# A change to a kernel

A Trainium2 kernel in raw Bass. Each change is traced through the code before it is run; then its result is given, and at the end why.

## The inputs

From the reference program:

~~~python
D_MODEL = 1024
BATCH = 1
SEQ = 256
DEPTH = 2
HEAD_DIM = 64
HGRN_WIDTH = D_MODEL // 4
HGRN_HEADS = HGRN_WIDTH // HEAD_DIM
HGRN_KEY_DIM = HEAD_DIM
HGRN_VAL_DIM = HEAD_DIM
HGRN_KEY_WIDTH = HGRN_HEADS * HGRN_KEY_DIM
HGRN_CHUNK = 64
ATTN_WIDTH = 3 * D_MODEL // 8
ATTN_HEADS = ATTN_WIDTH // HEAD_DIM
DILATED_PAIRS = ((128, 1), (512, 4), (2048, 16))
ATTN_BLOCK = 128
NUM_BUCKETS = 32
MAX_DISTANCE = 2048
SSM_WIDTH = D_MODEL - HGRN_WIDTH - ATTN_WIDTH
SSM_HEADS = SSM_WIDTH // HEAD_DIM
SSM_GROUPS = 2
SSM_STATE = 128
SSM_CONV = 4
SSM_CHUNK = 64
SSM_CONV_CH = SSM_WIDTH + 2 * SSM_GROUPS * SSM_STATE
MIX_WIDTH = HGRN_WIDTH + ATTN_WIDTH + SSM_WIDTH
IN_SIZES = (HGRN_KEY_WIDTH, HGRN_KEY_WIDTH, HGRN_WIDTH, HGRN_WIDTH, ATTN_WIDTH, ATTN_WIDTH, ATTN_WIDTH, SSM_WIDTH, SSM_CONV_CH, SSM_HEADS)
IN_COLS = 2 * HGRN_KEY_WIDTH + 2 * HGRN_WIDTH + 3 * ATTN_WIDTH + SSM_WIDTH + SSM_CONV_CH + SSM_HEADS
PEER_HEADS = 8
PEER_NKEYS = 128
PEER_DKEY = 128
def setup_inputs(seed=0):
    out = dict(first_inputs(seed))
    for name, value in second_inputs(seed + 1).items():
        if name != "x":
            out[name + "_2"] = value
    return out
def setup_inputs(seed=0):
    import zlib
    import numpy as np
    out = dict(_drawn_inputs(seed))
    spreads = {}
    factors = {'hgrn_norm_w': 5.056,
     'q_norm_w': 8.0,
     'k_norm_w': 8.0,
     'rel_bias': 2.783,
     'ssm_d': 4.402,
     'ffn_norm_w': 8.0,
     'ret_gn_2': 8.0,
     'sg_ln_2': 8.0,
     'norm_xa_2': 8.0,
     'norm_mem_2': 8.0,
     'norm_ffn_2': 3.745,
     'final_norm_2': 2.852}
    for name, (base, spread) in spreads.items():
        noise = np.random.default_rng([zlib.crc32(name.encode()), seed]).standard_normal(out[name].shape)
        drawn = base * np.exp(spread * noise) if base else spread * noise
        out[name] = jnp.asarray(drawn.astype(out[name].dtype))
    for name, factor in factors.items():
        out[name] = (out[name] * factor).astype(out[name].dtype)
    return out
~~~

## The kernel

This version passes the check below. Parts that the changes do not touch are left out, as marked.

~~~python
from collections import defaultdict
from contextlib import ExitStack, contextmanager
import numpy as np
import concourse.bass as bass
from concourse import mybir
ALU = mybir.AluOpType
ACT = mybir.ActivationFunctionType
AX = mybir.AxisListType
F32 = mybir.dt.float32
F32R = mybir.dt.float32r
U32 = mybir.dt.uint32
BF16 = mybir.dt.bfloat16
I32 = mybir.dt.int32
P = 128
T = 256
D = 1024
TT = T // P
KD = D // P
# ... lines 19 to 38 left out
GROUP = 8
# ... lines 40 to 43 left out
STAGES = 4
# ... lines 45 to 49 left out
LEAD = HELD // 2 - 2
GATE_SPLIT = [LEAD, LEAD + 1]
# ... lines 52 to 54 left out
LEAD_SPLIT = [1, 2, 3, 5, 6, 8, 9, 10, 12, 13]
LEAD_LOADS = [2, 0, 1, 3, 5, 4, 6, 7, 8, 9, 10, 12, 11, 13, *GATE_SPLIT]
# ... lines 57 to 66 left out
OUT_SLOTS = 3
HELD_SLOTS = 4
# ... lines 69 to 73 left out
HYBRID_BLOCKS = [
    ("w_in", 0, KD, 0, 512), ("w_in", 0, KD, 512, 256), ("w_in", 0, KD, 768, 512), ("w_in", 0, KD, 1280, 512),
    ("w_in", 0, KD, 2560, 512), ("w_in", 0, KD, 3072, 390), ("w_in", 0, KD, 1792, 512), ("w_in", 0, KD, 2304, 256),
    ("w_out", 0, KD, 0, 512), ("w_out", 0, KD, 512, 512),
    ("peer_w_query", 0, KD, 0, 512), ("peer_w_query", 0, KD, 512, 512),
# ... lines 79 to 85 left out
HI_SLOTS, RAW_SLOTS, CHUNK_SIZE = 4, 8, 1024
# ... lines 87 to 143 left out
for _name, _n in [("attn_norm", KD), ("ffn_norm", KD), ("mix_norm", KD), ("q_norm", 1), ("k_norm", 1),
# ... lines 145 to 148 left out
for _name, _n in [("norm_mix", KD), ("norm_xa", KD), ("norm_mem", KD), ("norm_ffn", KD), ("ret_gn", 4),
# ... lines 150 to 159 left out
    def __init__(self, before=None):
# ... lines 161 to 274 left out
def build(nc, dram, out, steps):
    ctx = ExitStack()
    with ctx:
        def sb(name, shape, dt=F32):
            return ctx.enter_context(nc.sbuf_tensor(name, shape, dt))
        for name in ("vector", "scalar", "tensor", "pool", *(f"dma_w{n}" for n in range(RAW_SLOTS)), "dma_down0", "dma_down1", "dma_up0",
                     "dma_up1", "dma_start", "dma_const", "dma_params", "dma_bias_out", "dma_bias_in", "dma_out", "dma_spill", "dma_front0", "dma_front1", "dma_back", *(f"dma_late{n}" for n in range(STAGES))):
            steps.semaphores[name] = ctx.enter_context(nc.semaphore(name))
        X = sb("x_res", [P, TT, D])
        with nc.sbuf_tensor("h_t", [P, KD, T], F32) as HT:
            pass
        HT_LO = sb("h_t_lo", [P, KD, T], F32R)
        with nc.sbuf_tensor("ring_lo", [P, RAW_SLOTS, CHUNK_SIZE], F32R) as RAW_LO:
            pass
        RING = sb("ring", [P, 2, 4096])
        RAW = RING[:, :, :].rearrange("p a (b n) -> p (a b) n", n=CHUNK_SIZE)
        COMMON = sb("common_sb", [P, N_COMMON])
        with nc.sbuf_tensor("hot_second0", [P, GROUP, 2, P], F32R) as HOT2_EVEN:
            pass
        with nc.sbuf_tensor("h_t_expert", [P, KD, T], F32R) as HT_EXPERT:
            pass
        PHASE = sb("phase_sb", [P, max(N_PHASE_CONST, KD * T)])
        HPAR = sb("hybrid_params", [P, N_HYBRID])
        LB = sb("lower", [P, 16])
        STAT = sb("stat", [P, 128])
        with nc.sbuf_tensor("one_hot", [P, 3072], F32) as ONE:
            pass
        with nc.sbuf_tensor("hot_first", [P, 2, GROUP, P], F32R) as HOT1, \
                nc.sbuf_tensor("hot_mask", [P, GROUP, P], BF16) as MASK:
            pass
        with nc.sbuf_tensor("out_hi", [P, OUT_SLOTS, D], F32R) as OUT_HI:
            pass
        with ExitStack() as second:
            second.enter_context(nc.sbuf_tensor("before_ya", [P, 3 * 512], F32))
            YA_HI = second.enter_context(nc.sbuf_tensor("ya_hi", [P, 2, T], F32R))
        GELU = sb("gelu", [P, 2, 512])
        COEF_HI, COEF_LO = sb("coef_hi", [P, 2, 512], F32R), sb("coef_lo", [P, 2, 512], F32R)
        KEYS = sb("keys", [P, P])
        with nc.sbuf_tensor("out_lo", [P, OUT_SLOTS, D], F32R) as OUT_LO:
            pass
        HOT2_ODD = sb("hot_second1", [P, GROUP, 2, P], F32R)
        with nc.sbuf_tensor("hk_first", [P, T], F32) as HK_FIRST, nc.sbuf_tensor("hk_second", [P, T, 2], BF16) as HK_SECOND, \
                nc.sbuf_tensor("gate_parts", [P, T, 2], F32R) as PARTS:
            pass
        sb("parts_room", [P, 4 * T])
        HOT2 = (HOT2_EVEN, HOT2_ODD)
        with nc.sbuf_tensor("arena", [P, 32768 + STAGES * GROUP * 64], F32) as ARENA:
            pass
        with ExitStack() as second:
            def over(name, shape, dt=F32R):
                return second.enter_context(nc.sbuf_tensor(name, shape, dt))
            BRANCH_LO = over("branch_lo", [P, KD, T])
            over("before_mem", [P, N_SPAR], F32)
            MT_HI, MT_LO = over("mt_hi", [P, KD, T]), over("mt_lo", [P, KD, T])
            over("before_w", [P, 2 * KD * T], F32)
            W_HI = over("w_hi", [P, HI_SLOTS, CHUNK_SIZE])
            FF_HI, FF_LO = over("ff_hi", [P, KF, T]), over("ff_lo", [P, KF, T])
            over("before_branch", [P, 4112], F32)
            BRANCH_HI = over("branch_hi", [P, 6, T])
        sb("arena_gates", [P, GATES])
# ... lines 335 to 341 stand in the diff
        with nc.sbuf_tensor("held_hi", [P, HELD_SLOTS, 512], F32R) as HELD_HI:
            pass
        with nc.sbuf_tensor("gate_hi1", [P, D], F32R) as GATE_HI1, nc.sbuf_tensor("gate_hi2", [P, D], F32R) as GATE_HI2:
            pass
        HT_HI = sb("h_t_hi", [P, KD, T], F32R)
        NUMBERS = sb("numbers", [P, P], BF16)
        PS = ctx.enter_context(nc.psum_tensor("ps", [P, 8, 512], F32))
        IDENT, FLIP = COMMON[:, 0:P], COMMON[:, P:2 * P]
        ONES = LB[:, 4:5]
        IOTA, IOTA16 = COMMON[:, 2 * P:3 * P], COMMON[:, 3 * P:3 * P + 16]
        bias_rows = nc.dram_tensor("bias_rows", [AT_HEADS, REL], F32, kind="Internal").ap()
        bias_full = nc.dram_tensor("bias_full", [P, AT_HEADS * (T + P)], F32, kind="Internal").ap()
        late_gates = nc.dram_tensor("late_gates", [P, T * 64], F32, kind="Internal").ap()
        mem_next = nc.dram_tensor("mem_next", [P, KD * T], F32, kind="Internal").ap()
        def carve(start, *sizes):
            pieces = []
            for n in sizes:
                pieces.append(ARENA[:, start:start + n])
                start += n
            assert start <= 32768, start
            return pieces, start
        def split(ap, pattern, **sizes):
            return ap.rearrange(pattern, **sizes)
        (SCR_,), after_scr = carve(0, TT * D)
        SCR = split(SCR_, "p (t d) -> p t d", t=TT)
        (HQ, FS, HV, KEY, QKN, U, XB, XC), score_at = carve(
            after_scr, 2 * T, 2 * T, TT * HG_W, 2 * T, TT * 768, TT * 1792, CONV_TILES * (T + 3), CONV_TILES * T)
        HQ, FS, KEY = (split(a, "p (c t) -> p c t", c=2) for a in (HQ, FS, KEY))
        HV, QKN, U = (split(a, "p (t n) -> p t n", t=TT) for a in (HV, QKN, U))
        XB, XC = (split(a, "p (c t) -> p c t", c=CONV_TILES) for a in (XB, XC))
        (SCORE, PT, XDT, XSK, SZ), mix_at = carve(score_at, AT_HEADS * (T + P), AT_HEADS * 3 * P, *[TT * SS_W] * 3)
        PT = split(PT, "p (h k t) -> p h k t", h=AT_HEADS, k=3)
        QKSQ = score_at + AT_HEADS * (T + P)
        heads_at = mix_at + TT * D + AT_HEADS * (T + P) + 6 * T + T + TT * 64 + AT_HEADS * T + 6 * T
        QKSQ, HEADS, HEADS_SQ = (ARENA[:, a:a + n] for a, n in ((QKSQ, 1536), (heads_at, 512), (heads_at + 512, 512)))
        XDT, XSK, SZ = (split(a, "p (t n) -> p t n", t=TT) for a in (XDT, XSK, SZ))
        decayed, end = carve(score_at + AT_HEADS * (T + P), *[2 * T] * 8)
        assert end <= mix_at
        W128, W64 = (split(a, "p (c n s) -> p c n s", c=2, s=CHUNK) for a in decayed[0:2])
        LOGF = decayed[0]
        DECAYED = {span: decayed[2 + n] for n, span in enumerate(SPANS)}
        (MIX, BIAS, DT, DC, CD, HANK, QKT, SUM, RISE, GRAM, CROSS, RESET, DIAGONAL, ROOT), _ = carve(
            mix_at, TT * D, AT_HEADS * (T + P), 6 * T, T, TT * 64, AT_HEADS * T, 6 * T, 2 * T, 2 * T, 4 * T, 2 * T, 2 * T,
            TT * P, T)
        MIX = split(MIX, "p (t d) -> p t d", t=TT)
        DT = split(DT, "p (k t) -> p k t", k=6)
        CD = split(CD, "p (t n) -> p t n", t=TT)
        HANK = split(HANK, "p (h i) -> p h i", h=AT_HEADS)
        QKT = split(QKT, "p (c t) -> p c t", c=6)
        SCORE1, BIAS1 = (split(a[:, 0:AT_HEADS * T], "p (h s) -> p h s", h=AT_HEADS) for a in (SCORE, BIAS))
        SCORE0, BIAS0 = (split(a[:, AT_HEADS * T:], "p (h s) -> p h s", h=AT_HEADS) for a in (SCORE, BIAS))
# ... lines 393 to 416 left out
        (SPAR, _, MT, MK, MV, _, Z3, YA, QKVG, ZG, GT, MER, QKR, QKT2, DM, MEMW), _ = carve(
            after_scr, N_SPAR, KD * T, KD * T, KD * T, TT * D, HI_SLOTS * CHUNK_SIZE, N_Z3, 2 * T, TT * 1536,
            TT * 512, TT * 3 * D, TT * D, TT * 512, 4 * T, 4 * (T + P), DEPTH * KD)
# ... lines 420 to 423 left out
        QX, SX, PTX = QKVG[:, 0:KD * T], GT[:, 0:TT * 4 * T], GT[:, TT * 4 * T:2 * TT * 4 * T]
        ABC, RT, R = DM[:, 0:4 * T], SCR_[:, 2 * T:6 * T], QKR
        MEMX, MV, MER = (split(a, "p (t n) -> p t n", t=TT) for a in (MEMX, MV, MER))
        MT, MK, MEM_NEXT, QX = (split(a, "p (k t) -> p k t", k=KD) for a in (MT, MK, MEM_NEXT, QX))
# ... lines 428 to 461 left out
            k, w = front_shape(j)
            return of[:, 4 * (j % 2) + n, 0:k * w].rearrange("p (k w) -> p k w", w=w)
        def front_hi(j, n):
            slot = FRONT.index((j, n)) % FRONT_SLOTS
            k, w = front_shape(j)
            return (OUT_LO, OUT_HI)[slot // 3][:, slot % 3, 0:k * w].rearrange("p (k w) -> p k w", w=w)
        def split_block(sp, l, j, n):
            before = next((i for i in range(j - 2, -1, -2) if (i, n) in FRONT), None)
            if before is not None:
                sp.e.wait_ge(*sp.at(f"h{before}c{n}_mm"))
            name, _, _, c0, w = HYBRID_BLOCKS[j]
            k, cols, slot = front_shape(j)[0], COLUMNS[name], 4 * (j % 2) + n
            ap = bass.AP(tensor=dram[name].tensor, offset=l * (D * cols) + k * n * P * cols + c0,
                         ap=[[cols, P], [P * cols, k], [1, w]])
            sp.e.dma_start(front_raw(j, n, RAW), ap).then_inc(*sp.count(f"h{j}c{n}_in", f"dma_w{slot}"))
        def front_high(a, *chunks):
            for j, n in chunks:
                g = FRONT.index((j, n))
                a.e.wait_ge(*a.at(f"h{j}c{n}_in"))
                if g >= FRONT_SLOTS:
                    a.e.wait_ge(*a.at("h{}c{}_mm".format(*FRONT[g - FRONT_SLOTS])))
                a.e.activation(front_hi(j, n), front_raw(j, n, RAW), ACT.Copy).then_inc(*a.count(f"h{j}c{n}_hi"))
        def front_low(v, *chunks):
            for j, n in chunks:
                v.e.wait_ge(*v.at(f"h{j}c{n}_hi"))
                v.e.tensor_tensor(front_raw(j, n, RAW_LO), front_raw(j, n, RAW), front_hi(j, n).bitcast(F32), ALU.subtract) \
                    .then_inc(*v.count(f"h{j}c{n}_lo"))
        def front_chunk(pe, j, n, tag, x, free=()):
            k, w = front_shape(j)
            pe.e.wait_ge(*pe.at(f"l1{k * n // 4}{tag}" if tag[0] == "@" else f"{tag}_l1{k * n // 4}"))
            pe.e.wait_ge(*pe.at(f"h{j}c{n}_lo"))
            for name in free:
                pe.e.wait_ge(*pe.at(name))
            hi, lo = front_hi(j, n), front_raw(j, n, RAW_LO)
            last = KD // k - 1
            if j in (0, 4, 5, 10, 11):
                for c in range(-(-w // P)):
                    cw = min(P, w - c * P)
                    for kc in range(k):
                        for i, (y, z) in enumerate(((hi, x[0]), (hi, x[1]), (lo, x[0]))):
                            m = pe.e.matmul(PS[0:cw, 2 * (j % 2) + c // 2, (c % 2) * T:(c % 2 + 1) * T],
                                            y[:, kc, c * P:c * P + cw], z[:, k * n + kc, :],
                                            start=n == 0 and c % 2 == 0 and kc == 0 and i == 0,
                                            stop=n == last and kc == k - 1 and i == 2, skip_group_check=True)
            else:
                for t in range(TT):
                    o = slice(t * P, (t + 1) * P)
                    for kc in range(k):
                        for i, (z, y) in enumerate(((x[0], hi), (x[0], lo), (x[1], hi))):
                            m = pe.e.matmul(PS[:, 2 * (j % 2) + t, 0:w], z[:, k * n + kc, o], y[:, kc, :],
                                            start=n == 0 and kc == 0 and i == 0, stop=n == last and kc == k - 1 and i == 2)
            m.then_inc(*pe.count(f"h{j}c{n}_mm"))
# ... lines 514 to 524 stand in the diff
            n = 2 * LEAD_SPLIT.index(b) + j - LEAD_SLOTS
            return f"act_half{LEAD_SPLIT[n // 2]}{n % 2}" if n >= 0 else "h11_mm"
        def lead_raw(b, j, of):
            slot, part = LEAD_PLACE[b]
            return of[:, 4 * slot + 2 * part + j, :]
        def lead_high(a, b, js=(0, 1)):
            a.e.wait_ge(*a.at(f"down_in{b}"))
            for j in js:
                a.e.wait_ge(*a.at(lead_slot_free(b, j)))
                a.e.activation(lead_slot(b, j), lead_raw(b, j, RAW), ACT.Copy).then_inc(*a.count(f"lead_hi{b}{j}"))
        def lead_low(e, b, j):
            e.e.wait_ge(*e.at(f"lead_hi{b}{j}"))
            e.e.tensor_tensor(lead_raw(b, j, RAW_LO), lead_raw(b, j, RAW), lead_slot(b, j).bitcast(F32), ALU.subtract) \
                .then_inc(*e.count(f"lead_lo{b}{j}"))
        def lead_lows(p, sort):
            p.e.wait_ge(*p.at(sort))
            for b, j in LOWS[sort]:
                lead_low(p, b, j)
        def place_taken(b):
            users = [i for i in LOADS[:LOADS.index(b)] if LEAD_PLACE[i] == LEAD_PLACE[b]]
            slot, part = LEAD_PLACE[b]
            return f"act_mm{users[-1]}" if users else f"h{10 + slot}c{2 * part + 1}_mm"
        def held_block(sp, b, l):
            slot, part = LEAD_PLACE[b]
            ap = bass.AP(tensor=dram["peer_down"].tensor, offset=l * (NKEYS * NKEYS * D) + b * (2 * P * D),
                         ap=[[D, P], [P * D, 2], [1, D]])
            view = RING[:, slot, 2 * D * part:2 * D * (part + 1)].rearrange("p (j n) -> p j n", j=2)
            sp.e.dma_start(view, ap).then_inc(*sp.count(f"down_in{b}", f"dma_{'up' if part else 'down'}{slot}"))
        def peer_block(sp, which, b, slot, l, name=None):
            n = 2 * D
            if which == "down":
                ap = bass.AP(tensor=dram["peer_down"].tensor, offset=l * (NKEYS * NKEYS * D) + b * (2 * P * D),
                             ap=[[D, P], [P * D, 2], [1, D]])
                view = RING[:, slot, 0:n].rearrange("p (j n) -> p j n", j=2)
            else:
                ap = bass.AP(tensor=dram["peer_up"].tensor, offset=l * (NKEYS * NKEYS * D) + b * (2 * D),
                             ap=[[NKEYS * D, P], [1, n]])
                view = RING[:, slot, n:2 * n]
            sp.e.dma_start(view, ap).then_inc(*sp.count(name, f"dma_{which}{slot}"))
        def late_stage(n):
            return 32768 + (n % STAGES if n >= STAGES else n - STAGES) * GROUP * 64
        def gates_of(s):
            early, late = s * FEW * 64, late_stage(s // 2) + s % 2 * FEW * 64
            whole = ARENA[:, early:early + 1]
            return bass.AP(tensor=whole.tensor, offset=whole.offset,
                           ap=[whole.ap[0], [late - early, 2], [64, FEW], [1, 64]])
        def gate_sums(s, part):
            bank = GATE_BANKS[s % 3]
            sums = PS[:, bank:bank + 2, :].rearrange("p b (j i n) -> p (b j) i n", i=2, n=P)
            return sums[:, :, part, :].rearrange("p k (h n) -> p h k n", h=2)
        def raw(which, slot):
            return RING[:, slot, 0:2 * D] if which == "down" else RING[:, slot, 2 * D:4 * D]
# ... lines 577 to 679 left out
        def hybrid_pool(p):
            for l in p.layers("hybrid", DEPTH):
# ... lines 682 to 707 left out
                else:
                    p.e.dma_start(KEYS[:, 0:KD], bass.AP(tensor=dram["second_par"].tensor, offset=SECOND_PARAMS["norm_mix"][0],
                                                         ap=[[N_SECOND, P], [1, KD]])) \
                        .then_inc(*p.count(f"params@in{DEPTH}", "dma_params"))
        def hybrid_scalar(a, l):
# ... lines 713 to 819 left out
            taps(EARLY, "h4_ev")
            front_high(a, (5, 3))
            a.e.wait_ge(*a.at("hg_ms"))
            a.e.activation(STAT[:, 120:128], STAT[:, 112:120], ACT.Sqrt).then_inc(*a.count("hg_sd"))
            front_high(a, (6, 0), (6, 1), (6, 2), (6, 3))
            a.e.wait_ge(*a.at("at_max"))
            for h in range(AT_HEADS):
                for t, s in ((0, SCORE0), (1, SCORE1)):
                    c = t * AT_HEADS + h
                    a.e.activation(s[:, h, :], s[:, h, :], ACT.Exp, bias=STAT[:, c:c + 1],
                                   accum_out=STAT[:, 12 + c:13 + c]) \
                        .then_inc(*a.count(f"at_exp{h}" if t else None))
            taps(LATE, "h5_ev")
            a.e.wait_ge(*a.at("dt_neg"))
            a.e.activation(DT[0:SS_HEADS, 3, :], DT[0:SS_HEADS, 2, :], ACT.Exp).then_inc(*a.count())
            a.e.activation(STAT[0:SS_HEADS, 56:57], hpar("a_log")[0:SS_HEADS], ACT.Exp).then_inc(*a.count())
            a.e.wait_ge(*a.mine())
            a.e.activation(DT[0:SS_HEADS, 3, :], DT[0:SS_HEADS, 3, :], ACT.Ln, bias=1.0).then_inc(*a.count("dt_log"))
            for n in range(5):
                a.e.wait_ge(*a.at(f"pt{n}"))
                w = min(4, 18 - 4 * n) * P
                a.e.activation(PT.rearrange("p h k t -> p (h k t)")[:, n * 512:n * 512 + w], PS[:, PROB_BANKS[n], 0:w],
                               ACT.Copy).then_inc(*a.count(f"pt{n}_ev"))
            front_high(a, (7, 0), (7, 1))
            a.e.wait_ge(*a.at("conv"))
            for c in range(CONV_TILES):
                a.e.activation(XC[:, c, :], XC[:, c, :], ACT.Silu, bias=hpar("conv_b", c, c + 1)) \
                    .then_inc(*a.count(f"xc{c}"))
            tokens_out(6)
            for g in (1, 0):
                a.e.wait_ge(*a.at(f"dec{g}"))
                a.e.activation(DEC[:, 3 * g:3 * g + 3, :], DEC[:, 3 * g:3 * g + 3, :], ACT.Exp).then_inc(*a.count(f"dec_exp{g}"))
            front_high(a, (8, 0), (8, 1))
            tokens_out(7)
            a.e.wait_ge(*a.mine())
            a.e.activation(SZ, U[:, :, 1408:1792], ACT.Silu).then_inc(*a.count("z_silu"))
            root_table(a)
            norm_high(a, "mx", PIECES[:2])
            front_high(a, (9, 0), (9, 1))
            a.e.wait_ge(*a.at("ss_ms"))
            a.e.activation(STAT[:, 24:28], STAT[:, 16:20], ACT.Sqrt).then_inc(*a.count("ss_sd"))
            front_high(a, (8, 2), (8, 3))
            norm_high(a, "mx", PIECES[2:])
            front_high(a, (9, 2), (9, 3))
            front_high(a, (10, 0))
            query_squares(8)
            norm_high(a, "n2", PIECES[:2])
            front_high(a, (10, 1), (11, 0))
            query_squares(9)
            norm_high(a, "n2", PIECES[2:])
            norm_root(a, "n2")
# ... lines 871 to 876 stand in the diff
                    to = SC[:, t, :, :].rearrange("p (h c) n -> p h c n", c=2)[:, 4 * (b % 2):4 * (b % 2) + 4, b // 2, :]
                    a.e.activation(to, PS[:, 4 - 4 * t + b, :].rearrange("p (h n) -> p h n", h=4), ACT.Copy) \
                        .then_inc(*a.count(f"key_ev{t}" if b == 3 else None))
                if t == 0:
                    lead_high(a, LEAD_SPLIT[0])
            def act_out(b):
                a.e.wait_ge(*a.at(f"act_mm{b}"))
                a.e.activation(act_of(b), PS[:, act_bank(b), :], ACT.Gelu_apprx_tanh).then_inc(*a.count(f"act_ev{b}"))
            lead_high(a, LEAD_SPLIT[1])
            for b in range(LEAD):
                if b in LEAD_SPLIT and b not in LEAD_SPLIT[-2:]:
                    lead_high(a, LEAD_SPLIT[LEAD_SPLIT.index(b) + 2])
                if b == LEAD - 2:
                    lead_high(a, LEAD)
                if b == LEAD - 1:
                    lead_high(a, LEAD + 1, (0,))
                act_out(b)
                if b == LEAD - 3:
                    a.e.wait_ge(*a.at("best_off"))
                    a.e.activation(BESTV, OFF, ACT.Exp).then_inc(*a.count("best_exp"))
            def hot_high(n):
                a.e.wait_ge(*a.at(f"mask{n}"))
                if n >= 2:
                    a.e.wait_ge(*a.at(f"sum{2 * n - 3}"))
                for j in range(GROUP):
                    at = n * GROUP + j
                    a.e.activation(HOT2[n % 2][:, j, 0, :], MASK[:, j, :], ACT.Copy,
                                   scale=PARTS[:, at, 0:1].bitcast(F32)) \
                        .then_inc(*a.count(f"hot_high{n}" if j == GROUP - 1 else None))
            def gates_high(s):
                if s // 2 >= STAGES and s % 2 == 0:
                    a.e.wait_ge(*a.at(f"late_out{s // 2 - STAGES}"))
                a.e.wait_ge(*a.at(f"sum{s}"))
                a.e.activation(gates_of(s), gate_sums(s, 0), ACT.Copy).then_inc(*a.count(f"high{s}"))
            def acts_out(s):
                for b in range(LEAD, HELD):
                    if (QUARTER[s - 1] if s else -1) < 4 * (b - LEAD) + 3 <= QUARTER[s]:
                        act_out(b)
            for n in range(GROUPS_OF_TOKENS + 1):
# ... lines 916 to 922 stand in the diff
                if n == 0:
                    acts_out(0)
                if n:
                    gates_high(2 * n - 2)
                    if n > 1:
                        acts_out(2 * n - 2)
            gates_high(SUMS - 1)
            for b in range(LEAD, HELD):
                if 4 * (b - LEAD) + 3 > QUARTER[SUMS - 2]:
                    act_out(b)
            def high(which, slot, name):
                to = DOWN_HI if which == "down" else UP_HI
                a.e.activation(to[:, slot, :], raw(which, slot), ACT.Copy).then_inc(*a.count(name))
            def up_high(b, j):
                a.e.wait_ge(*a.at(f"up_in{b}{j}" if b >= 2 else f"up_in{b}"))
                if SPLIT.index(b) < 2:
                    a.e.wait_ge(*a.at(f"sum{SUMS - 1}"))
                if 2 * SPLIT.index(b) + j >= OUT_SLOTS:
                    a.e.wait_ge(*a.at(out_slot_free(b, j)))
                a.e.activation(OUT_HI[:, out_slot(b, j), :], up_raw(b, j), ACT.Copy).then_inc(*a.count(f"up_hi{b}{j}"))
            for b in range(HELD):
                if b < STAGES:
                    a.e.wait_ge(*a.at(f"late_out{GROUPS_OF_TOKENS - STAGES + b}"))
                if b + 1 in SPLIT:
                    up_high(b + 1, 0)
                    a.e.wait_ge(*a.at(f"fold{b + 1}"))
                    if SPLIT.index(b + 1) >= HELD_SLOTS:
                        a.e.wait_ge(*a.at(f"out_mm{SPLIT[SPLIT.index(b + 1) - HELD_SLOTS]}1"))
                    a.e.activation(held_slot(b + 1), act_of(b + 1), ACT.Copy).then_inc(*a.count(f"held_hi{b + 1}"))
                    up_high(b + 1, 1)
                if b == HELD - 10:
                    a.e.activation(HT_EXPERT[:, :, :], HT[:, :, :], ACT.Copy).then_inc(*a.count("ht_hi"))
                if b in (HELD - 7, HELD - 4):
                    slot = int(b == HELD - 4)
                    a.e.wait_ge(*a.at("out_mm151"))
                    a.e.wait_ge(*a.at(f"down_in{HELD + slot}"))
                    high("down", slot, f"down_hi_first{slot}")
            a.e.wait_ge(*a.at("up_first0"))
            a.e.wait_ge(*a.at(f"out_mm{HELD - 5}1"))
            high("up", 0, "up_hi_first")
            def gelu(b, name):
                a.e.activation(GELU[:, b, :], PS[:, 4 + b, :], ACT.Gelu_apprx_tanh).then_inc(*a.count(name))
            def coef_high(b, name):
                a.e.activation(COEF_HI[:, b, :], GELU[:, b, :], ACT.Copy).then_inc(*a.count(name))
            a.e.wait_ge(*a.at("act_in_first"))
            with a.loop("peer", BLOCKS // 4 - 1):
                a.e.wait_ge(*a.at("act_in0", back=1))
                a.e.wait_ge(*a.at("coef_lo0", back=1))
                gelu(0, "gelu0")
                a.e.wait_ge(*a.at("down0"))
                high("down", 0, "down_hi0")
                a.e.wait_ge(*a.at("coef0"))
# ... lines 975 to 1004 left out
        def hybrid_tensor(pe, l):
# ... lines 1006 to 1198 left out
                    if t == 0 and h == PEER_HEADS // 2:
                        pe.e.wait_ge(*pe.at("h11_ev"))
                    for c in range(2):
                        r = 64 * c
                        m = pe.e.matmul(PS[:, 4 - 4 * t + 2 * c + h // 4, (h % 4) * P:(h % 4 + 1) * P],
                                        PQ[r:r + 64, h, t * P:(t + 1) * P], KEYS[r:r + 64, :], start=True, stop=True)
                m.then_inc(*pe.count(f"key_mm{t}"))
            def out_half(b, coefficients, j, first):
                for t in range(TT):
                    for half in range(2):
                        at = 2 * D + j * D + half * 512
                        m = pe.e.matmul(PS[:, 2 * t + half, :], coefficients[:, t * P:(t + 1) * P],
                                        RING[:, b, at:at + 512], start=first, stop=False, skip_group_check=True)
                return m
            def sums(s):
                n, bank = s // 2, GATE_BANKS[s % 3]
                if s % 2 == 0:
                    pe.e.wait_ge(*pe.at(f"hot_low{n}"))
                    pe.e.wait_ge(*pe.at(f"hot_high{n}"))
                if s >= 3:
                    pe.e.wait_ge(*pe.at(f"low{s - 3}"))
                for j in range(FEW):
                    k, at = s % 2 * FEW + j, j % 2 * T
                    m = pe.e.matmul(PS[:, bank + j // 2, at:at + T], HOT1[:, n % 2, k, :],
                                    HOT2[n % 2][:, k, :, :].rearrange("p i n -> p (i n)"), start=True, stop=True)
                m.then_inc(*pe.count(f"sum{s}"))
            def act_quarter(b, q):
                if q == 0:
                    pe.e.wait_ge(*pe.at(f"down_in{b}"))
                    pe.e.wait_ge(*pe.at("key_ev0" if b < 2 else f"act_ev{b - 2}"))
                j, first = divmod(q, 2)
                for kc in range(4 * first, 4 * first + 4):
                    m = pe.e.matmul(PS[:, act_bank(b), j * T:(j + 1) * T],
                                    lead_raw(b, j, RAW)[:, kc * P:(kc + 1) * P], HT[:, kc, :],
                                    start=kc == 0, stop=kc == KD - 1)
                if q == 3:
                    m.then_inc(*pe.count(f"act_mm{b}"))
            def passes_quarter(b, q):
                j, first = divmod(q, 2)
                if q == 0:
                    pe.e.wait_ge(*pe.at("key_ev0" if b < 2 else f"act_ev{b - 2}"))
                if first == 0:
                    pe.e.wait_ge(*pe.at(f"lead_lo{b}{j}"))
                hi, lo = lead_slot(b, j), lead_raw(b, j, RAW_LO)
                for kc in range(4 * first, 4 * first + 4):
                    o = slice(kc * P, (kc + 1) * P)
                    for n, (w, x) in enumerate(((hi, LEAD_X_HI), (hi, LEAD_X_LO), (lo, LEAD_X_HI))):
                        m = pe.e.matmul(PS[:, act_bank(b), j * T:(j + 1) * T], w[:, o], x[:, kc, :],
                                        start=kc == 0 and n == 0, stop=kc == KD - 1 and n == 2)
                if first:
                    m.then_inc(*pe.count(f"act_half{b}{j}"))
# ... lines 1250 to 1261 stand in the diff
            for b in range(2):
                pe.e.wait_ge(*pe.at(f"act_ev{b}"))
            pe.e.wait_ge(*pe.at("hkr"))
            for t in range(TT):
                for c in range(3):
                    m = pe.e.transpose(PS[:, t, c * P:(c + 1) * P], HKR[:, t, c, :], IDENT)
                m.then_inc(*pe.count(f"hk_t{t}"))
            for n in range(4 * (HELD - LEAD)):
                act_part(LEAD + n // 4, n % 4)
                for s in range(SUMS):
                    if QUARTER[s] == n:
                        sums(s)
            for b in range(HELD):
                for j in range(2):
                    if b in SPLIT:
                        pe.e.wait_ge(*pe.at(f"held_lo{b}"))
                        pe.e.wait_ge(*pe.at(f"up_lo{b}{j}"))
                        for t in range(TT):
                            o = slice(j * T + t * P, j * T + (t + 1) * P)
                            hi, lo = held_slot(b)[:, o], HELD_LO[:, b, o]
                            for half in range(2):
                                c = slice(half * 512, (half + 1) * 512)
                                w_hi, w_lo = OUT_HI[:, out_slot(b, j), c], OUT_LO[:, out_slot(b, j), c]
                                for x, w in ((hi, w_hi), (hi, w_lo), (lo, w_hi)):
                                    m = pe.e.matmul(PS[:, 2 * t + half, :], x, w, start=False, stop=False,
                                                    skip_group_check=True)
                    else:
                        pe.e.wait_ge(*pe.at(f"fold{b}"))
                        pe.e.wait_ge(*pe.at(f"up_in{b}{j}" if b >= 2 else f"up_in{b}"))
                        m = out_half(b % 2, act_of(b)[:, j * T:(j + 1) * T], j, b == 0 and j == 0)
                    m.then_inc(*pe.count(f"out_mm{b}{j}"))
            def act_in_parts(b):
                for j in range(2):
                    for kc in range(KD):
                        o = slice(j * D + kc * P, j * D + (kc + 1) * P)
                        passes = ((DOWN_HI, HT_EXPERT), (DOWN_HI, HT_LO), (DOWN_LO, HT_EXPERT))
                        for n, (w, x) in enumerate(passes):
                            m = pe.e.matmul(PS[:, 4 + b, j * T:(j + 1) * T], w[:, b, o], x[:, kc, :],
                                            start=kc == 0 and n == 0, stop=kc == KD - 1 and n == 2)
                return m
            def out_sums(b, j, t, half, last=False):
                o = slice(j * D + half * 512, j * D + (half + 1) * 512)
                c = slice(j * T + t * P, j * T + (t + 1) * P)
                passes = ((COEF_HI, UP_HI), (COEF_HI, UP_LO), (COEF_LO, UP_HI))
                for n, (x, w) in enumerate(passes):
                    m = pe.e.matmul(PS[:, 2 * t + half, :], x[:, b, c], w[:, b, o], start=False,
                                    stop=last and n == 2, skip_group_check=True)
                return m
            def out_of_parts(b):
                for j in range(2):
                    for t in range(TT):
# ... lines 1313 to 1370 left out
        def hybrid_vector(v, l):
# ... lines 1372 to 1649 left out
            front_low(v, (8, 1))
            v.e.wait_ge(*v.at("z_silu"))
            group_squares(0)
            group_squares(1)
            rstd("ss", 4, SS_W // GROUPS, 16, 24)
            for t in range(TT):
                v.e.tensor_tensor(MIX[:, t, HG_W + AT_W:D].rearrange("p (g n) -> p g n", g=GROUPS),
                                  XSK[:, t, :].rearrange("p (g n) -> p g n", g=GROUPS),
                                  bc(STAT[:, 24 + 2 * t:26 + 2 * t], SS_W // GROUPS), ALU.mult) \
                    .then_inc(*v.count("mix" if t else None))
            front_low(v, (9, 0), (9, 1))
            scaled_piece(v, "mx", (4, 6), hpar("mix_norm"), 0, 1)
            scaled_piece(v, "mx", (4, 6), hpar("mix_norm"), 1, 1)
            low_piece(v, "mx", 0, 1)
            low_piece(v, "mx", 1, 1)
            front_low(v, (8, 2), (8, 3), (9, 2), (9, 3))
            def add(j):
                v.e.wait_ge(*v.at(f"h{j}_mm"))
                for t in range(TT):
                    x = X[:, t, (j - 8) * 512:(j - 7) * 512]
                    v.e.tensor_tensor(x, PS[:, 2 * (j % 2) + t, :], x, ALU.add).then_inc(*v.count(f"h{j}_x{t}"))
            norm = hpar("ffn_norm")
            add(8)
            front_low(v, (10, 0))
            scaled_piece(v, "n2", (4, 6), norm, 0, 0)
            scaled_piece(v, "n2", (4, 6), norm, 1, 0)
            low_piece(v, "n2", 0, 0, HT_EXPERT)
            low_piece(v, "n2", 1, 0, HT_EXPERT)
            add(9)
            front_low(v, (10, 1))
            scaled_piece(v, "n2", (4, 6), norm, 0, 1)
            scaled_piece(v, "n2", (4, 6), norm, 1, 1)
            front_low(v, (11, 0))
            low_piece(v, "n2", 0, 1, HT_EXPERT)
            low_piece(v, "n2", 1, 1, HT_EXPERT)
            norm_rstd(v, "n2")
            for t in range(TT):
                v.e.tensor_scalar(DIAGONAL[:, t * P:(t + 1) * P], IDENT, STAT[:, 54 + t:55 + t], None, ALU.mult) \
                    .then_inc(*v.count("n2_diagonal" if t else None))
            front_low(v, (11, 1), (10, 2), (10, 3))
            v.e.wait_ge(*v.at("n2_rows"))
            v.e.tensor_copy(ROOT, PS[:, 4, 0:T]).then_inc(*v.count())
            front_low(v, (11, 2), (11, 3))
            v.e.wait_ge(*v.mine())
            v.e.tensor_tensor(HT[:, :, :], HT[:, :, :], ROOT.unsqueeze(1).broadcast_to([P, KD, T]), ALU.mult).then_inc(*v.count("ht"))
            for j in (10, 11):
                v.e.wait_ge(*v.at(f"h{j}_mm"))
                for b in range(2):
                    h = 4 * (j - 10) + 2 * b
                    v.e.tensor_tensor(PQ[:, h:h + 2, :], PS[:, 2 * (j % 2) + b, :].rearrange("p (h t) -> p h t", h=2), rows,
                                      ALU.mult).then_inc(*v.count(f"h{j}_ev" if b else None))
                if j == 10:
# ... lines 1702 to 1707 stand in the diff
            def gates_low(s):
                v.e.wait_ge(*v.at(f"high{s}"))
                v.e.tensor_tensor(gates_of(s), gate_sums(s, 1), gates_of(s), ALU.add).then_inc(*v.count(f"low{s}"))
            def hot(n):
                at = n * GROUP
                numbers = IOTA.unsqueeze(1).broadcast_to([P, GROUP, P])
                halves = NUMBERS[:, :].rearrange("p (a b) -> p a b", b=2).unsqueeze(1).broadcast_to([P, GROUP, P // 2, 2])
                second = HK_SECOND[:, at:at + GROUP, :].unsqueeze(2).broadcast_to([P, GROUP, P // 2, 2])
                def each(ap):
                    return ap.unsqueeze(2).broadcast_to([P, GROUP, P])
                if n >= 2:
                    v.e.wait_ge(*v.at(f"sum{2 * n - 3}"))
                v.e.tensor_tensor(HOT1[:, n % 2, :, :], numbers, each(HK_FIRST[:, at:at + GROUP]), ALU.is_equal) \
                    .then_inc(*v.count())
                if n >= 2:
                    gates_low(2 * n - 4)
                if n:
                    v.e.wait_ge(*v.at(f"hot_high{n - 1}"))
                v.e.wait_ge(*v.mine(2 if n >= 2 else 1))
                v.e.tensor_tensor(MASK[:, :, :].rearrange("p j (a b) -> p j a b", b=2), halves, second, ALU.is_equal) \
                    .then_inc(*v.count(f"mask{n}"))
                if n >= 2:
                    gates_low(2 * n - 3)
                v.e.wait_ge(*v.at(f"mask{n}"))
                v.e.tensor_tensor(HOT2[n % 2][:, :, 1, :], MASK[:, :, :], each(PARTS[:, at:at + GROUP, 1].bitcast(F32)),
                                  ALU.mult).then_inc(*v.count(f"hot_low{n}"))
            def fold(n, w):
                act = ARENA[:, GATES + 512 * n:GATES + 512 * (n + w)].rearrange("p (j t) -> p j t", t=T)
                v.e.wait_ge(*v.at(f"act_ev{n + w - 1}"))
                v.e.tensor_tensor(act, act, G[:, :, 2 * n:2 * (n + w)].rearrange("p t j -> p j t"), ALU.mult) \
                    .then_inc(*v.count(f"fold{n}"))
                for k in range(1, w):
                    v.mark(f"fold{n + k}")
            for n in range(GROUPS_OF_TOKENS):
                hot(n)
                if n == 0:
                    lead_low(v, LEAD + 1, 1)
            for s in range(SUMS - 4, SUMS):
                gates_low(s)
            v.e.wait_ge(*v.mine())
            fold(0, 1)
            fold(1, 1)
            def up_low(b, j):
                v.e.wait_ge(*v.at(f"up_hi{b}{j}"))
                v.e.tensor_tensor(OUT_LO[:, out_slot(b, j), :], up_raw(b, j),
                                  OUT_HI[:, out_slot(b, j), :].bitcast(F32), ALU.subtract) \
                    .then_inc(*v.count(f"up_lo{b}{j}"))
            def low(which, slot, name):
                hi, lo = (DOWN_HI, DOWN_LO) if which == "down" else (UP_HI, UP_LO)
                v.e.tensor_tensor(lo[:, slot, :], raw(which, slot), hi[:, slot, :].bitcast(F32), ALU.subtract) \
                    .then_inc(*v.count(name))
            for b in range(HELD):
# ... lines 1760 to 1914 left out
        def choice_gates(v):
# ... lines 1916 to 1927 left out
            for b, j in ((LEAD, 0), (LEAD, 1), (LEAD + 1, 0)):
                lead_low(v, b, j)
# ... lines 1930 to 1964 left out
        def norm_squares(a, tag, ready, only=None, to=SCR):
# ... lines 1966 to 2559 left out
        def second_vector(v):
# ... lines 2561 to 2599 left out
            def mem_scaled(l, to, name):
                for t, half in PIECES:
                    v.e.wait_ge(*v.at(f"mem_t{t}{half}"))
                    w = MEMW[:, l * KD + 4 * half:l * KD + 4 * half + 4].unsqueeze(2).broadcast_to([P, 4, P])
# ... lines 2604 to 2612 left out
            for l in range(DEPTH):
                if l == 0:
                    s, weight = DEPTH, KEYS[:, 0:KD]
# ... lines 2616 to 2994 left out
def layouts(i):
# ... lines 2996 to 2999 left out
    a["peer_down"] = i["peer_down"].reshape(DEPTH, NKEYS, NKEYS, KD, P).transpose(0, 2, 4, 3, 1)
# ... lines 3001 to 3041 left out
~~~

## The check

Each version is built for the chip and then run in the instruction-level simulator with its race detector on. The run must end, and the outputs must be finite and agree with the reference within bounds. A version can fail by a data race, a semaphore race, a deadlock, NaN or inf, wrong values, a read of memory that it has not written, or a refusal by the build. The simulator fills memory that was never written with NaN and refuses most reads of bytes that still belong to an earlier tile.

## Change 1, to the kernel above

~~~diff
--- before.py
+++ after.py
@@ -335,7 +335,8 @@
         with nc.sbuf_tensor("held_lo", [P, HELD, 512], F32R) as HELD_LO:
             pass
         with nc.sbuf_tensor("before_gate_hi", [P, 18 * 512], F32), nc.sbuf_tensor("gate_hi0", [P, D], F32R) as GATE_HI0, \
-                nc.sbuf_tensor("lead_x_hi", [P, KD, T], F32R) as LEAD_X_HI, nc.sbuf_tensor("lead_x_lo", [P, KD, T], F32R) as LEAD_X_LO:
+                nc.sbuf_tensor("lead_x_hi", [P, KD, T], F32R) as LEAD_X_HI, nc.sbuf_tensor("lead_x_lo", [P, KD, T], F32R) as LEAD_X_LO, \
+                nc.sbuf_tensor("first_hi", [P, 2, D], F32R) as FIRST_HI:
             pass
         DOWN_HI, DOWN_LO = sb("down_hi", [P, 2, 2 * D], F32R), sb("down_lo", [P, 2, 2 * D], F32R)
         UP_HI, UP_LO = sb("up_hi", [P, 2, 2 * D], F32R), sb("up_lo", [P, 2, 2 * D], F32R)
@@ -514,11 +515,15 @@
             if n == last:
                 pe.mark(f"h{j}_mm")
         def lead_slot(b, j):
+            if b == 0:
+                return FIRST_HI[:, j, :]
             if b in GATE_SPLIT:
                 return (GATE_HI0, GATE_HI1, GATE_HI2)[(2 * (b - LEAD) + j) % 3][:, :]
             n = (2 * LEAD_SPLIT.index(b) + j) % LEAD_SLOTS
             return (OUT_LO[:, n, :] if n < OUT_SLOTS else OUT_HI[:, n - OUT_SLOTS + 1, :])
         def lead_slot_free(b, j):
+            if b == 0:
+                return "ht"
             if b in GATE_SPLIT:
                 n = 2 * (b - LEAD) + j - 3
                 return f"act_half{LEAD + n // 2}{n % 2}" if n >= 0 else "h11_mm"
@@ -871,6 +876,7 @@
             front_high(a, (11, 1), (10, 2), (10, 3), (11, 2), (11, 3))
             a.e.wait_ge(*a.at("ht"))
             a.e.activation(LEAD_X_HI[:, :, :], HT[:, :, :], ACT.Copy).then_inc(*a.count("lead_ht_hi"))
+            lead_high(a, 0)
             for t in range(TT):
                 a.e.wait_ge(*a.at(f"key_mm{t}"))
                 for b in range(4):
@@ -916,7 +922,7 @@
                 if n >= 2:
                     gates_high(2 * n - 3)
                     acts_out(2 * n - 3)
-                if n == 1:
+                if n == 0:
                     lead_high(a, LEAD + 1, (1,))
                 if n < GROUPS_OF_TOKENS:
                     hot_high(n)
@@ -1250,12 +1256,12 @@
                 if q == 3:
                     pe.mark(f"act_mm{b}")
             def act_part(b, q):
-                if b in LEAD_SPLIT or b in GATE_SPLIT:
+                if b == 0 or b in LEAD_SPLIT or b in GATE_SPLIT:
                     passes_quarter(b, q)
                 else:
                     act_quarter(b, q)
             for b in range(LEAD):
-                if b == LEAD_SPLIT[0]:
+                if b == 0:
                     pe.e.wait_ge(*pe.at("lead_ht_lo"))
                 for q in range(4):
                     act_part(b, q)
@@ -1702,6 +1708,7 @@
                     v.e.wait_ge(*v.at("lead_ht_hi"))
                     v.e.tensor_tensor(LEAD_X_LO[:, :, :], HT[:, :, :], LEAD_X_HI[:, :, :].bitcast(F32), ALU.subtract) \
                         .then_inc(*v.count("lead_ht_lo"))
+                lead_low(v, 0, j - 10)
             for t in range(TT):
                 top_keys(v, t)
             choice_gates(v)
~~~

### Trace

1. The hunks, in order.
 - Allocation: adds `FIRST_HI [P, 2, D]` F32R behind `lead_x_lo`, in the overlay that DOWN/UP take over.
 - `lead_slot`/`lead_slot_free`: block 0 maps to `FIRST_HI[:, j, :]`, free name "ht".
 - Scalar: `lead_high(a, 0)` after `lead_ht_hi`; two activations, new counts `lead_hi00` and `lead_hi01`.
 - Scalar loop: `lead_high(a, LEAD + 1, (1,))` moves from n == 1 to n == 0, ahead of `hot_high(0)`.
 - Tensor: block 0 goes through `passes_quarter`; the wait on `lead_ht_lo` moves from block 1 to block 0.
 - Vector: `lead_low(v, 0, j - 10)` for j = 10 and 11; new counts `lead_lo00` and `lead_lo01`.

2. Constants. `LEAD_LOADS` names blocks 0..13 and then `GATE_SPLIT`, so LEAD = 14 and GATE_SPLIT = [14, 15]. LEAD = HELD // 2 - 2 gives HELD 32 or 33. The arena's gate part plus 512 per held block ending at 32768 points to 32.

3. Does the new tensor fit? Bytes per partition: 18·512·4 = 36864; gate_hi0 4096 makes 40960; lead_x_hi 8192 makes 49152; lead_x_lo 8192 makes 57344; first_hi 8192 makes 65536. The tensors placed there afterwards, DOWN_HI, DOWN_LO, UP_HI and UP_LO, are 4·16384 = 65536. The end is the same byte, so no new top of SBUF arises and nothing beyond UP_LO is touched.

4. Whose bytes are these? FIRST_HI is 57344..65535, which is `UP_LO[:, 1, :]` and HELD_LO blocks 28..31. Could a HELD_LO write catch a live FIRST_HI? `fold(28, 2)` waits `act_ev29`, which follows `act_mm28` on TensorE. Block 0's `act_half01` comes before that, and the Trainium skill (TensorE page) states that MATMULs start and complete in program order. The code writing `held_lo` is left out, but the low part of a block needs that block's folded activations.
 In the other direction, UP_LO of the previous layer is last read by that layer's output matmuls. The activation writing FIRST_HI follows `a.e.wait_ge(*a.at("ht"))`, and `ht` derives from X, which takes those sums. The chain closes it.

5. Are reads of FIRST_HI covered? Writer: `a.e.activation(lead_slot(b, j), lead_raw(b, j, RAW), ACT.Copy)` counting `lead_hi0j`. First reader: VectorE `lead_low`, waiting `lead_hi0j`. Second reader: TensorE, waiting `lead_lo0j`, which implies `lead_hi0j`. Both halves j = 0 and 1 are written. The operands are SBUF F32/F32R of width 1024, as for the other split blocks.

6. Raw bytes of block 0. `lead_low` overwrites the RAW place through RAW_LO. ScalarE's read of that half finished at `lead_hi0j`; the load landed at `down_in0`. Does anyone still read the raw value? Previously `act_quarter(0, ·)` did; `act_part` now routes b == 0 to `passes_quarter`, so no plain reader remains. The next load into the place waits `act_mm{users[-1]}`; `act_quarter` counted it, and `passes_quarter` does `pe.mark(f"act_mm{b}")` at q == 3, right after `act_half01`. `act_out(0)` uses the same mark.

7. Operands of the three passes: LEAD_X_HI and LEAD_X_LO. The moved line `if b == 0: pe.e.wait_ge(*pe.at("lead_ht_lo"))` stands before the first quarter. `lead_ht_lo` itself waits `lead_ht_hi`. Bank: `act_bank(0)` is still guarded by `key_ev0`, kept in `passes_quarter` at q == 0. Starts: kc == 0 and n == 0 for each j, with columns j·T disjoint. The j = 1 start clears the bits of the bank after j = 0's group ended, and the data stay, as for the other split blocks.

8. Slot arithmetic of the others. `LEAD_SPLIT` is unchanged, so `LEAD_SPLIT.index(b)` and the OUT_LO/OUT_HI slots are the same; block 0 returns before the index lookup. The Pool's LOWS table is left out; block 0's low parts are named only on VectorE in the printed lines.

9. Can `lead_high(a, 0)` block the start? It waits `down_in0`. The load waits `place_taken(0)`: either `h1xc.._mm`, or an earlier user. Only block 2 is loaded before it. Sharing with block 2 would mean waiting `act_mm2`, behind `act_mm0` on TensorE, already impossible before the change. So it waits for chunks of h10 or h11. Those need `front_high` (all issued just above on ScalarE) and `front_low` (all issued before `ht` on VectorE). Blocks 10 and 11 write banks 0,1 and 2,3, so h11's matmuls need no `h10_ev`.
 VectorE at j = 10: `h10_ev`, then `lead_ht_hi`, then `lead_low(0, 0)` waiting `lead_hi00`, before it handles j = 11. TensorE's key matmuls wait `h11_ev`, but neither `down_in0` nor `lead_hi00` waits on them. No cycle. At j = 11, `lead_hi01` is likewise independent of the key products.

10. The moved `lead_high(a, 15, (1,))`. Slot (2·1 + 1) % 3 = 0, GATE_HI0; the free name has n = 0, so `act_half140`. ScalarE now waits `act_half140` before `hot_high(0)`. TensorE reaches it through `act_part(14, 0)` and `act_part(14, 1)`. The first waits `act_ev12`, issued by ScalarE in its earlier loop, and `lead_lo140`, issued by VectorE in `choice_gates`. Neither needs `hot_high(0)`.

11. Is a `sums` between them? After each quarter TensorE runs `sums(s)` where `QUARTER[s] == n`, and `sums(0)` waits `hot_high0`. If QUARTER[0] were 0, TensorE would stop at `sums(0)` before `act_part(14, 1)`, ScalarE would stop at `act_half140`, and that is a cycle. If QUARTER[0] is 1 or more, `act_half140` is counted before `sums(0)` and the order is free. QUARTER's definition is left out.
 What bounds it? The old version ran `acts_out(0)` at n == 0 before block 15's second half was split at n == 1; with QUARTER[0] ≥ 7 it would have waited on `act_mm15` and hung. So QUARTER[0] ≤ 6. There is no printed lower bound. There are 72 quarters for 64 sums, leaving slack for a head start, though an even spread would begin at 0. The question stays open.

12. VectorE's side of the move: after `hot(0)`, `lead_low(v, 15, 1)` waits `lead_hi151`. ScalarE now issues that before `hot_high(0)`, with no need of `mask0`, so VectorE is not held longer than before. `hot(1)`'s wait on `hot_high0` follows and is met by the next ScalarE instructions. GATE_HI0's previous reader is block 14 half 0, closed by `act_half140`.

13. `v.mine()` users after the new VectorE instructions: an extra count just moves the wait later in VectorE's own stream. `hot(0)`'s `mine(1)` follows instructions of its own.

14. Weighing. Memory, written-before-read, banks and marks close. The riskiest new access is FIRST_HI over UP_LO, closed by the wait on "ht" and by TensorE order. The one open fault is a deadlock if QUARTER[0] is 0, resting on an unseen list; a sensible schedule lets the gate products start later than the first quarter of block 14. The forecast is a pass, with deadlock as the main alternative.

Verdict before the run: it passes the check (chance of passing: 73 in 100).

### Result

The version failed with a data race.

~~~text
RaceCondition: Single-core race (core 0)
READ(arena) without proper synchronization with prior op WRITE(first_hi) which is Activation instruction #150, but this READ is only synchronized with Activation instructions through #147.
Prior Instruction I-1973 : ACT Activation wait:S[vector]>=231 out=[dt.float32r@first_hi_set+1024:[[2048, 128], [1, 1024]]] in=[dt.float32@ring_set+5120:[[8192, 128], [1, 1024]], 0, 1, 0] func=ActivationFunctionType.Copy  update:S[scalar]++1
Current Instruction I-20183 : DVE TensorTensor wait:S[tensor]>=85 out=[dt.float32@arena_set+2048:[[34816, 128], [1, 512]]] in=[dt.float32@ps_set:[[4096, 128], [1, 512]], dt.float32@arena_set+32405:[[34816, 128], [0, 2], [1, 256]]] op=AluOpType.mult  update:S[vector]++1
~~~

## Trying a fix

Activation #150 writes `FIRST_HI[:, 1, :]` (`first_hi`+1024) from `lead_high(a, 0)`. The VectorE read takes PS bank 0 and `arena`+32405, two broadcasts of 256: `ROOT`, read when block 10 is scaled into `PQ`. With GATES likely 16384, `first_hi` starts 14336 words past it, at arena word 30720; half 1 is 31744..32767 and contains `ROOT`, 32405..32660. The new `return "ht"` waits only for the scaling of `HT`, but `ROOT` is read again for h10 and h11. Half 1 thus needs `h11_ev`, counted on the last `PQ` product. Half 0 ends below `ROOT` and may keep "ht", which it must, since VectorE waits for `lead_hi00` before it handles block 11. Moving `ROOT` would rest on left-out scratch placement.

~~~diff
--- before.py
+++ after.py
@@ -524,5 +524,5 @@
         def lead_slot_free(b, j):
             if b == 0:
-                return "ht"
+                return "h11_ev" if j else "ht"
             if b in GATE_SPLIT:
                 n = 2 * (b - LEAD) + j - 3
~~~

ScalarE now overwrites `ROOT` only after the h10 and h11 products have read it. `lead_low(v, 0, 1)` follows `h11_ev` in VectorE's own stream, and h11's matmuls need no later ScalarE instruction, so the wait adds no cycle. No count or space changes. What remains is the moved `lead_high(a, LEAD + 1, (1,))`, which deadlocks if `QUARTER[0]` is 0, and possible left-out scratch under `FIRST_HI`. Both seem less likely than a pass. Chance of passing: 80 in 100.

The patched version passed the check.

The patch cures the fault in the simulator, though it was not run on a chip: half 1 waits for the last product that reads `ROOT`. It gives up the overlap of that split with the `PQ` products. "which it must" is false: half 0 could also wait for `h10_ev`, counted before `lead_low(v, 0, 0)`. The run also ends with block 15's moved split in place. The definitions of GATES and `rows` are left out, as is some code that may use scratch under `FIRST_HI`. That `rows` reads `ROOT` rests on the message: the sizes in the printed `carve` calls put `ROOT` at arena word 32405.

## Why change 1 failed

Engines synchronize only through semaphores (the Trainium skill, architecture page), so a wait on "ht" covers VectorE only up to the `HT` multiply. Before the change `LEAD_X_LO` ended just below `FIRST_HI`, and nothing printed wrote over `ROOT` between that multiply and the last `PQ` product. A chip's results could be wrong: `PQ` could be scaled by expert weights.

The trace in hindsight. Step 4 failed. It asked "Whose bytes are these?" and answered only with `UP_LO[:, 1, :]` and HELD_LO blocks 28..31. The same bytes are also the end of the carved part of `ARENA`. "The chain closes it" holds for the previous layer's `UP_LO`, but "ht" does not end every use of the region. Step 14 was therefore false where it said that memory closes, where it took `FIRST_HI` over `UP_LO` for the riskiest new access, and where it called the possible deadlock the one open fault.

Step 3 had the relative offset, 57344 bytes. Adding the start of the overlay and summing the printed `carve` calls would have shown which piece lies there. The printed multiplies into `PQ` by `rows`, which follow `count("ht")`, were the place to test.

Step 9 traced the waits in this stretch of VectorE, but looked only for cycles. Step 11's open deadlock is answered by the run: the patched version keeps the moved `lead_high(a, LEAD + 1, (1,))` and ends, so `sums(0)` does not block it there.

To carry over. When a tensor is overlaid on a shared arena, convert its range to arena offsets and compare it with every carved piece still read or written after the wait that releases the writer, as well as with the tensors that take over later.
